# A change to a kernel

A Trainium2 kernel in raw Bass. Each change is traced through the code before it is run; then its result is given, and at the end why.

## The inputs

From the reference program:

~~~python
D_MODEL = 1024
BATCH = 1
SEQ = 512
DEPTH = 2
CTX_LEN = 256
GRID_W = 64
BLOCK = 128
WINDOW = 128
ROPE_BASE = 10000.0
EPS = 1e-6
NEG_INF = -1e30
H_A = 8
HKV_A = 2
G_A = H_A // HKV_A
HD_A = 64
SCALE_A = HD_A ** -0.5
H_B = 8
Q_LORA = 384
KV_LORA = 256
NOPE_B = 64
ROPE_B = 32
V_B = 64
SCALE_B = (NOPE_B + ROPE_B) ** -0.5
W_C = 512
CONV_K = 3
W_BRANCH = 512
IN_SIZES = (H_A * HD_A, HKV_A * HD_A, HKV_A * HD_A, W_BRANCH,
            Q_LORA, KV_LORA, ROPE_B, W_BRANCH,
            W_C, W_C, W_C, W_BRANCH,
            D_MODEL, D_MODEL, D_MODEL)
D_IN = sum(IN_SIZES)
HEAD_DIM = 64
Q_BLOCK = 128
NEG_BIG = -1e30
F_MIN = 1e-6
A_HEADS = 6
A_KV_HEADS = 2
ROPE_THETA = 10000.0
B_HEADS = 4
B_KEY_DIM = 64
B_CHUNK = 64
C_HEADS = 6
C_KV_HEADS = 2
C_BRANCHES = ((128, 1), (512, 4), (2048, 16))
D_FF = 2816
CONV_W = 3
A_W = A_HEADS * HEAD_DIM
B_W = B_HEADS * HEAD_DIM
B_K = B_HEADS * B_KEY_DIM
C_W = C_HEADS * HEAD_DIM
MIX_W = A_W + B_W + C_W
IN_W = sum(SPLITS)
def setup_inputs(seed=0):
    out = dict(first_inputs(seed))
    for name, value in second_inputs(seed + 1).items():
        if name != "x":
            out[name + "_2"] = value
    return out
def setup_inputs(seed=0):
    import zlib
    import numpy as np
    out = dict(_drawn_inputs(seed))
    spreads = {}
    factors = {'sink': 8.0,
     'g_qa': 8.0,
     'g_kva': 8.0,
     'b_ada_2': 2.681,
     'norm_g_2': 4.975,
     'a_q_norm_2': 8.0,
     'a_k_norm_2': 8.0,
     'b_out_norm_2': 8.0,
     'c_q_norm_2': 8.0,
     'c_k_norm_2': 8.0,
     'conv_b_2': 7.842}
    for name, (base, spread) in spreads.items():
        noise = np.random.default_rng([zlib.crc32(name.encode()), seed]).standard_normal(out[name].shape)
        drawn = base * np.exp(spread * noise) if base else spread * noise
        out[name] = jnp.asarray(drawn.astype(out[name].dtype))
    for name, factor in factors.items():
        out[name] = (out[name] * factor).astype(out[name].dtype)
    return out
~~~

## The kernel

This version passes the check below. Parts that the changes do not touch are left out, as marked.

~~~python
import numpy as np
import concourse.bass as bass
from concourse import mybir
from contextlib import ExitStack
F32 = mybir.dt.float32
F32R = mybir.dt.float32r
I32 = mybir.dt.int32
ALU = mybir.AluOpType
ACT = mybir.ActivationFunctionType
AX = mybir.AxisListType
P = 128
DM = 1024
KD = DM // P
SEQ = 512
CTX = 256
# ... lines 16 to 18 left out
DEPTH = 2
EPS = 1e-6
ARENA_KB = 207.75
NEG = -1e30
# ... lines 23 to 25 left out
HEADS_A, HEADS_B = 8, 8
# ... lines 27 to 64 left out
    for name, key, source, start, n in rows:
# ... lines 66 to 72 left out
VECTOR_BATCHES, COLUMN = vector_rows()
# ... lines 74 to 79 left out
def constants():
    ident = np.eye(P, dtype=np.float32)
    ones = np.ones((P, P), np.float32)
    blocks = np.kron(np.eye(2, dtype=np.float32), np.ones((64, 64), np.float32))
    def rotation(n, group):
        half = group // 2
# ... lines 86 to 102 left out
    after = np.where(k <= q, 0.0, NEG).astype(np.float32)
# ... lines 104 to 114 left out
    bias = [np.where(count > 0, -float(s) * np.abs(d) + np.log(np.maximum(count, 1)), NEG) for s in slopes]
    bias = np.concatenate(bias, 1)
# ... lines 117 to 134 left out
class Ledger:
    def __init__(self, known):
        self.known, self.events, self.count = known, {}, {}
    def up(self, sem, key=None):
# ... lines 139 to 143 left out
    def at(self, sem, key):
        if sem.name.startswith("evacuated"):
            return self.events["use", key]
        return self.known[sem.name, key] if self.known else 1
    def slot(self, key):
        return self.events["slot", key]
def program(nc, D, out, known, stop=None):
    led = Ledger(known)
    up, at = led.up, led.at
    ctx = ExitStack()
    with ctx:
        BASE = 16544
        ctx.enter_context(nc.sbuf_tensor("arena", [P, int(ARENA_KB * 256)], F32))
# ... lines 157 to 165 left out
        MA = R0 + 48
# ... lines 167 to 175 left out
        CK = RAWK + 34
        VEC = place("VEC", [P, VCOLS], CK)
        CK += VCOLS * 4 / 1024
        CONST = place("CONST", [P, 7 * P], CK)
# ... lines 180 to 183 left out
        ident, ones, blockones, rot_a, rot_32, mask_prev, mask_next = (CONST[:, i * P:(i + 1) * P] for i in range(7))
# ... lines 185 to 195 left out
        SMALL = place("SMALL", [P, 64], CK); CK += .25
        epsb = place("epsb", [P, 8], CK); CK += .0625
        NMAX = place("NMAX", [P, 48], CK); CK += .1875
# ... lines 199 to 227 left out
        KR = place("KR", [P, NT], MA + 30)
# ... lines 229 to 236 left out
        YUA = place("YUA", [P, 4, NT], MA + 33)
        SA = [place(f"SA{h}", [P, 640], MA + 51 + 2.5 * h) for h in range(2)]
        PA = [[place(f"PA{i}{h}", [P, 640], MA + 56 + 5 * i + 2.5 * h) for h in range(2)] for i in range(2)]
        PTA = [[place(f"PTA{i}{h}", [P, 640], MA + 66 + 5 * i + 2.5 * h) for h in range(2)] for i in range(2)]
        TAPE = place("TAPE", [P, 640], MA + 76)
        QS = place("QS", [P, HEADS_B, NT], MA + 48)
        KS = [place(f"KS{h}", [P, NT], MA + kb) for h, kb in enumerate((0, 3, 6, 9, 12, 15, 45))] + [KR]
# ... lines 244 to 248 left out
        PT = [[place(f"PT{i}{h}", [P, NT], MA + 18 + 6 * i + 3 * h) for h in range(2)] for i in range(2)]
# ... lines 250 to 271 left out
        VN2 = dict(a=place("VNA", [P, NXB, P], R0 + 60), c=place("VNC", [P, NXB, P], R0 + 62))
# ... lines 273 to 284 left out
        DIAG = [place(f"DIAG{i}", [P, 2 * SEQ], B0 + 48 + 4 * i) for i in range(2)]
# ... lines 286 to 295 left out
        HSUM = place("HSUM", [P, 80], R0 + 47.125)
        HINV = place("HINV", [P, 80], R0 + 47.5)
        QP = [place(f"QP{i}", [P, SEQ], R0 + 48 + 2 * i) for i in range(2)]
        KP = [place(f"KP{i}", [P, SEQ], R0 + 52 + 2 * i) for i in range(2)]
        TB2 = place("TB2", [P, SEQ], R0 + 62)
# ... lines 301 to 310 stand in the diff
        split_value = sem("split_value")
        split_high = sem("split_high")
        split_low = sem("split_low")
        norm_low = sem("norm_low")
# ... lines 315 to 331 left out
        act_out = sem("act_out")
# ... lines 333 to 335 left out
        block = ctx.enter_context(nc.Block())
        def n_dmas(loads):
            return sum({"w_kvb_v": 2, "w_out_2": 5, "w_branch_a": 2}.get(x[0], 1) for x in loads)
# ... lines 339 to 344 left out
        PAIRS = [(j, qb) for j in range(HEADS_2 // 2) for qb in range(NXB)]
        def pair_probs(eng, a, l, n, h):
            key = (a, l, n, "s")
            if h == 1 and a == "a":
                eng.wait_ge(evacuated[led.slot(key)], at(evacuated[led.slot(key)], key))
# ... lines 350 to 365 left out
        def updated_tile(eng, k, context=False):
            rows = ((0, "postc" if context else "post"), "rows")
            if k == KD - 1:
                eng.wait_ge(evacuated[led.slot(rows)], at(evacuated[led.slot(rows)], rows))
            else:
                eng.wait_ge(dve_step, at(dve_step, (0, "xc" if context else "x", k)))
        def updated_half(eng, k, p):
            rows = ((1, "post"), "rows")
            if k == KD - 1 and p == 0:
                eng.wait_ge(evacuated[led.slot(rows)], at(evacuated[led.slot(rows)], rows))
            else:
                eng.wait_ge(dve_step, at(dve_step, (1, "x", k, p)))
        def latent_probs(l, n, h):
            return PRS[probs_slot[l]][h] if n % 2 else GV[h]
# ... lines 380 to 388 left out
        def vec(name, key, i=0):
# ... lines 390 to 397 left out
        def latent_units(l):
            got = []
# ... lines 400 to 404 left out
        def window_units(l):
            got = []
# ... lines 407 to 416 left out
        def window_keys(unit):
            return sum(n for _, n in unit[2])
        def window_blocks(unit):
            return [k // P for start, n in unit[2] for k in range(start, start + n, P)]
        def window_sums(l):
            parts = []
# ... lines 423 to 476 left out
        def entry_units(norm):
            _, l, _, i = norm
# ... lines 479 to 493 left out
        def pair_sums(j):
            return psum[2 + j % 2][:, 512:1024]
        def spread_place(n):
            return psum[3 if n < 6 else 2][:, 512:1024]
# ... lines 498 to 502 left out
                return [(q[1], k[0], 0, 1), (q[3], k[2], 2, 3), (q[2], KX, 0, 2), (QX, KX, 0, 3),
                        (q[2], k[1], 1, 2), (QX, k[1], 1, 3)]
            return [(q[0], k[1], 1, 0), (q[2], k[3], 3, 2), (QX, k[2], 2, 0), (q[1], k[2], 2, 1),
                    (QX, KX, 3, 0), (q[1], KX, 3, 1)]
# ... lines 507 to 513 stand in the diff
                    if group[0] % 4 == held[0]:
                        group[0] += 1
                    g = group[0] % 4
                    group[0] += 1
                led.events["slot", key] = g
                if uses[g]:
                    pe.wait_ge(evacuated[g], uses[g])
                if other_half[g]:
                    sem, read = other_half[g]
                    pe.wait_ge(sem, at(sem, read))
# ... lines 524 to 530 stand in the diff
                led.events["use", key] = uses[g]
            def reserve(key, loads, spare=None, after=None):
                slot = ring_count() % NWS if spare is None else spare
                led.events["unit", key] = len(units)
                units.append((key, loads, True, slot, after))
                return weight_tiles(slot), sum(1 for u in units if u[2])
# ... lines 537 to 542 left out
            def channels(ps, unit, kt, c0, width, H, L, T, k0=0, first=True, last=True, stride=P, new=None,
                         midway=None, tokens0=0):
                wh, wl = unit
                spans = segs(T) if tokens0 == 0 else [(0, T)]
                for k in range(kt):
# ... lines 548 to 552 left out
                    for i, (a, b) in enumerate(((w[0], H), (w[0], L), (w[1], H))):
                        for t0, tn in spans:
                            ins = nc.tensor.matmul(ps[0:width, t0:t0 + tn], a,
                                                   b[:, k0 + k, tokens0 + t0:tokens0 + t0 + tn],
                                                   start=first and k == 0 and i == 0,
                                                   stop=last and k == kt - 1 and i == 2)
# ... lines 559 to 630 left out
            def spread_pair(ps, c, columns):
                for tb in range(2):
                    ins = nc.tensor.matmul(ps[:, c + tb * P:c + (tb + 1) * P], columns[:, tb:tb + 1].to_broadcast([P, P]),
                                           ident, start=True, stop=True)
# ... lines 635 to 842 left out
            def got(key):
                g = led.slot(key)
                pe.wait_ge(evacuated[g], at(evacuated[g], key))
# ... lines 846 to 857 left out
            def turn_vectors(b0, b1):
# ... lines 859 to 861 left out
                ins.then_inc(*up(product_ready, ("vec", b0)))
# ... lines 863 to 939 left out
            def first_layer(l):
# ... lines 941 to 943 left out
                if l == 0:
                    pe.wait_ge(vec_in, 16 * sum(vector_dmas(b) for b in VECTOR_BATCHES[1:]))
# ... lines 946 to 1062 left out
            def latent_attention(l):
                us, parts = latent_units(l), window_sums(l)
                N = len(us)
                probs_slot[l] = ring_count() % NWS
                def scores(n):
                    j, qb, keys = us[n]
                    if n and us[n - 1][0] != j or n == 0:
                        got((l, "q", j))
                        got((l, "k", j))
                        if j % 2 == 0:
                            pe.wait_ge(to_pe, at(to_pe, (l, "qr", j // 2)))
                            pe.wait_ge(pool_out, at(pool_out, (l, "empty", j // 2)))
                        if j == 0:
                            pe.wait_ge(to_pe, at(to_pe, (l, "kr", "kept")))
                    qs = slice(qb * P, (qb + 1) * P)
                    for h in range(2):
                        half, c = open_group(("B", l, n, "s", h), h), 0
                        for start, m in keys:
                            ins = nc.tensor.matmul(half[:, c:c + m], QS[:, 2 * j + h, qs], KS[2 * j + h][:, start:start + m],
                                                   start=True, stop=True)
                            c += m
                        ins.then_inc(*up(product_ready, ("B", l, n, "s", h)))
# ... lines 1085 to 1098 stand in the diff
                    o = [i for i, x in enumerate(parts) if x[0] == j and x[1] <= qb * P < x[1] + x[2]][0]
                    if o >= 2 and qb * P == parts[o][1]:
                        pe.wait_ge(act_out, at(act_out, ("B", l, "sums", o - 2)))
                    c = 512 * (o % 2) + qb * P - parts[o][1]
                    blocks = window_blocks(us[n])
                    for i, b in enumerate(blocks):
                        for h in range(2):
                            ins = nc.tensor.matmul(sums[64 * h:64 * h + 64, c:c + P],
                                                   VB[:, b, (2 * j + h) * 64:(2 * j + h + 1) * 64],
                                                   PT[n % 2][h][:, i * P:(i + 1) * P],
                                                   start=i == 0, stop=i == len(blocks) - 1)
                    ins.then_inc(*up(product_ready, ("B", l, n, "o")))
                pe.wait_ge(to_pe, at(to_pe, (l, "kr")))
                sums = open_group(("B", l, "sums"), 3)
# ... lines 1113 to 1122 left out
            def window_attention(l):
                us, parts = window_units(l), window_sums(l)
                N = len(us)
                def scores(n):
                    j, qb, keys, _ = us[n]
                    halves = [open_group(("A", l, n, "s", h), h) for h in range(2)]
                    c = 0
                    for i, (start, m) in enumerate(keys):
                        for h in range(2):
                            hs = slice(64 * h, 64 * h + 64)
                            ins = nc.tensor.matmul(halves[h][:, c:c + m], QA[hs, j, qb * P:(qb + 1) * P],
                                                   KA[hs, start:start + m], start=True, stop=True)
                            if i == len(keys) - 1:
                                ins.then_inc(*up(product_ready, ("A", l, n, "s", h)))
# ... lines 1137 to 1150 stand in the diff
                    if o >= 2 and qb * P == parts[o][1]:
                        pe.wait_ge(act_out, at(act_out, ("A", l, "sums", o - 2)))
                    c = 512 * (o % 2) + qb * P - parts[o][1]
                    blocks = window_blocks(us[n])
                    for i, b in enumerate(blocks):
                        for h in range(2):
                            hs = slice(64 * h, 64 * h + 64)
                            ins = nc.tensor.matmul(sums[hs, c:c + P], VA[:, b, hs],
                                                   PTA[n % 2][h][:, i * P:(i + 1) * P],
                                                   start=i == 0, stop=i == len(blocks) - 1)
                    ins.then_inc(*up(product_ready, ("A", l, n, "o")))
                pe.wait_ge(to_pe, at(to_pe, (l, "qa", 4)))
                sums = open_group(("A", l, "sums"), 3)
                for n in range(N + 2):
                    if n < N:
                        scores(n)
                    if n == 0:
                        got((l, "vch", 0))
                        ps = open_group((l, "va"), 2)
                        for tb in range(NTB):
                            ins = nc.tensor.transpose(ps[:, tb * P:(tb + 1) * P], VCH[:, tb * P:(tb + 1) * P], ident)
# ... lines 1172 to 1180 left out
            def spread_sums(l, b, j, T):
# ... lines 1182 to 1184 left out
                for qb in range(T // P):
                    for h in range(2):
                        c = 2 * (j * (T // P) + qb) + h
                        ins = nc.tensor.matmul(ps[64 * h:64 * h + 64, qb * P:(qb + 1) * P],
                                               inverse[:, c:c + 1].to_broadcast([P, 64]), ident, start=True, stop=True)
                ins.then_inc(*up(product_ready, (l, "yN", b, j)))
            def rotate_a(l, j):
                got((l, "qa", j))
# ... lines 1193 to 1200 left out
            def w_in2(l, name, j):
                a = name[0]
                if name in ("aq", "cq") and j < 3:
                    pieces = [IN2[name] + j * 64, IN2[name] + (j + 3) * 64]
# ... lines 1205 to 1210 left out
            def open_beside(key, unit, sem, read):
                g = led.slot(unit)
                led.events["slot", key] = g
                other_half[g] = (sem, read)
# ... lines 1215 to 1274 left out
            def head_sums(l, a, j, ps=None, c0=0):
# ... lines 1276 to 1282 left out
                ins.then_inc(*up(product_ready, ("2", l, a, j, "sum")))
            def beside_attention(l, a, n):
                if a == "a" and n in SPREADS:
# ... lines 1286 to 1289 left out
                    else:
                        pe.wait_ge(act_out, at(act_out, (a, l, "sums", 0)))
# ... lines 1292 to 1298 left out
            def pair_attention(l, a):
                def scores(n):
                    j, qb = PAIRS[n]
# ... lines 1302 to 1312 left out
                def values(n):
                    j, qb = PAIRS[n]
# ... lines 1315 to 1325 left out
                    if qb == 0 and j >= 2:
                        pe.wait_ge(act_out, at(act_out, (a, l, "sums", j - 2)))
# ... lines 1328 to 1352 left out
            def recurrence(l):
# ... lines 1354 to 1366 left out
                for s, (t, d, i) in enumerate(ITEMS):
# ... lines 1368 to 1398 left out
                    for tb in range(NXB):
                        parts = [(DIAG[td % 2], SEQ, tb, tb)]
# ... lines 1401 to 1412 left out
                last = led.slot(("2", l, "pv", 3))
# ... lines 1414 to 1421 left out
            def second_layer(l):
# ... lines 1423 to 1426 left out
                for j in range(3):
                    if j == 2:
                        pe.wait_ge(act_out, at(act_out, ("c", l, "sums", 2)))
# ... lines 1430 to 1455 left out
                last = l == DEPTH - 1
# ... lines 1457 to 1508 left out
        def _(sp):
# ... lines 1510 to 1528 left out
            for n, (key, loads, split, _, _) in enumerate(units):
                if n >= NRAW:
                    if units[n - NRAW][2]:
                        sp.wait_ge(w_low, sum(1 for i in split_units if i <= n - NRAW))
                    else:
                        sp.wait_ge(mod_summed, n - NRAW + 1 - sum(1 for i in split_units if i <= n - NRAW))
# ... lines 1535 to 1572 left out
                if key[0] == "2" and key[2:] == ("wout", 0):
                    l = key[1]
                    sp.wait_ge(product_ready, led.events[product_ready.name, ("2", l, "pv", 3)])
                    sp.dma_start(CBIAS[:, :], D["bias"][:, :]).then_inc(bias_in, 16)
# ... lines 1577 to 1581 left out
        for n, (key, loads, split, _, _) in enumerate(units):
# ... lines 1583 to 1592 left out
        def _(act):
            A = nc.scalar.activation
            def split_weights(s):
# ... lines 1596 to 1602 left out
                A(weight_tiles(units[n][3])[0][:, 0:used], RAW[n % NRAW][:, 0:used], ACT.Copy).then_inc(*up(w_high))
            ahead = make_ahead(act, split_weights)
            def ready(key):
                act.wait_ge(product_ready, at(product_ready, key))
                return psum[led.slot(key)]
            def freed(key):
                return up(evacuated[led.slot(key)], key)
            def value_is_there(n_key, source=None):
                if source:
                    act.wait_ge(evacuated[led.slot(source)], at(evacuated[led.slot(source)], source))
                else:
                    act.wait_ge(split_value, at(split_value, n_key))
            def high(n_key, H, T, source=None):
                n = at_split(n_key)
                value_is_there(n_key, source)
                A(H, GV[n % 2][:, 0:T], ACT.Copy).then_inc(*up(split_high, n_key))
# ... lines 1619 to 1634 left out
            def root_blocks(key, blocks):
                ps = ready(key)
                b0, b1 = blocks[0], blocks[-1] + 1
                A(RCOL[:, b0:b1], ps[:, b0:b1], ACT.Sqrt, bias=epsb[:, 0:1], scale=1.0 / DM).then_inc(*freed(key))
            def load_root():
                A(SMALL[:, 7:8], epsb[:, 0:1], ACT.Sqrt)
            def root(key, T, n, rstd):
                ps = ready(key)
                A(rstd[:, 0:T], ps[:, 0:T], ACT.Sqrt, bias=epsb[:, 0:1], scale=1.0 / n).then_inc(*freed(key))
            for tb in range(NTB):
                ps = ready(("xT", tb))
                A(XT[:, :, tb * P:(tb + 1) * P], ps[:, :].rearrange("p (k t) -> p k t", t=P), ACT.Copy).then_inc(
# ... lines 1647 to 1655 left out
            A(LB[:, 8:16], LB[:, 0:8], ACT.Exp).then_inc(*up(act_out, "lb_exp"))
            def latent_attention(l):
                us, parts = latent_units(l), window_sums(l)
                N = len(us)
# ... lines 1660 to 1670 stand in the diff
                            key = ("B", l, n, "s", h)
                            act.wait_ge(to_act, at(to_act, ("B", l, n, h)))
                            if n >= 2:
                                act.wait_ge(product_ready, at(product_ready, ("B", l, n - 2, "t", h)))
                            c = 2 * n + h
                            A(latent_probs(l, n, h)[:, 0:keys], psum[led.slot(key)][:, 0:keys], ACT.Exp, bias=NMAX[:, c:c + 1],
                              accum_out=RSUM[:, c:c + 1]).then_inc(*freed(key))
                    for o, (j, t0, tn, last) in enumerate(parts):
                        if last == n - 3:
                            act.wait_ge(product_ready, at(product_ready, ("B", l, last, "o")))
                            A(YUB[:, j, t0:t0 + tn], psum[3][:, 512 * (o % 2):512 * (o % 2) + tn], ACT.Copy).then_inc(
                                *(freed(("B", l, "sums")) if o == len(parts) - 1 else up(act_out, ("B", l, "sums", o))))
            def window_attention(l):
                us, parts = window_units(l), window_sums(l)
                N = len(us)
# ... lines 1686 to 1696 stand in the diff
                            key = ("A", l, n, "s", h)
                            act.wait_ge(evacuated[led.slot(key)], at(evacuated[led.slot(key)], key))
                            if n >= 2:
                                act.wait_ge(product_ready, at(product_ready, ("A", l, n - 2, "t", h)))
                            c = 2 * n + h
                            A(PA[n % 2][h][:, 0:keys], SA[h][:, 0:keys], ACT.Exp, bias=NMAX[:, c:c + 1], scale=-1.0,
                              accum_out=RSUM[:, c:c + 1]).then_inc(*up(probs_ready, ("A", l, n, h)))
                    for o, (j, t0, tn, last) in enumerate(parts):
                        if last == n - 3:
                            act.wait_ge(product_ready, at(product_ready, ("A", l, last, "o")))
                            A(YUA[:, j, t0:t0 + tn], psum[3][:, 512 * (o % 2):512 * (o % 2) + tn], ACT.Copy).then_inc(
                                *(freed(("A", l, "sums")) if o == len(parts) - 1 else up(act_out, ("A", l, "sums", o))))
                act.wait_ge(to_act, at(to_act, ("A", l, "sinks")))
                A(SMALL[:, 16:16 + 2 * N], SMALL[:, 16:16 + 2 * N], ACT.Exp).then_inc(*up(act_out, ("A", l, "sinks")))
            def merge(l, b, T):
                for j in range(4):
                    z_high(l, b, j, T)
                gates(l, b, T)
# ... lines 1715 to 1724 left out
            def gates(l, b, T):
                for m0 in range(0, KD, 2):
                    ahead((l, "wb", b, m0))
                    for m in (m0, m0 + 1):
# ... lines 1729 to 1731 left out
                        if m >= 2:
                            old = (l, "br", b, m - 2)
                            act.wait_ge(evacuated[led.slot(old)], at(evacuated[led.slot(old)], old))
# ... lines 1735 to 1739 left out
            def first_layer(l):
# ... lines 1741 to 1745 left out
                for j in range(3):
# ... lines 1747 to 1750 left out
                    A(QLRAW[:, j, 0:T], ps[:, 0:T], ACT.Copy).then_inc(*freed(key))
                    if j < 2:
                        ahead(key, 3)
                for j in range(4):
# ... lines 1755 to 1765 left out
                    A(QA[:, j, 0:T], ps[:, 0:T], ACT.Copy, scale=0.125).then_inc(*freed(key))
# ... lines 1767 to 1774 left out
                for j in range(2):
# ... lines 1776 to 1778 left out
                    A(QLRAW[:, 3 + j, :], ps[:, 0:NT], ACT.Copy).then_inc(*freed(key))
                    if j == 0:
                        root((l, "qlb"), T, 384, RSTD)
                    act.wait_ge(evacuated[led.slot(key)], at(evacuated[led.slot(key)], key))
# ... lines 1783 to 1788 left out
                A(KR[:, :], ps[:, 0:NT], ACT.Copy).then_inc(*freed(key))
# ... lines 1790 to 1795 left out
                A(KA[:, :], ps[:, 0:NT], ACT.Copy).then_inc(*freed(key))
# ... lines 1797 to 1799 left out
                A(VCH[:, :], ps[:, 0:NT], ACT.Copy).then_inc(*freed(key))
                key = (l, "va")
                ps = ready(key)
                A(VA[:, :, :].rearrange("p b v -> p (b v)"), ps[:, 0:NT], ACT.Copy).then_inc(*freed(key))
                window_attention(l)
                for t in range(2):
# ... lines 1806 to 1808 left out
                    A(QRP[:, t, 0:T], ps[:, 0:T], ACT.Copy, scale=SCALE_B).then_inc(*freed(key))
# ... lines 1810 to 1830 left out
                for tb in range(NTB):
                    key = (l, "vb", tb)
                    ps = ready(key)
                    A(VB[:, tb, :], ps[:, 0:512], ACT.Copy).then_inc(*freed(key))
# ... lines 1835 to 1837 left out
                for j in range(4):
# ... lines 1839 to 1841 left out
                    if j:
                        act.wait_ge(evacuated[led.slot((l, "uc", j - 1))],
                                    at(evacuated[led.slot((l, "uc", j - 1))], (l, "uc", j - 1)))
                    A(CU[:, 0:T], ps[:, 0:T], ACT.Copy).then_inc(*freed(key))
# ... lines 1846 to 1852 left out
                for m in range(KD):
# ... lines 1854 to 1859 left out
                    A(OUT[:, m, 0:SEQ], ps[:, 0:SEQ], ACT.Copy).then_inc(*freed(key))
                outputs_by_part()
            def outputs_by_halves():
# ... lines 1863 to 1870 left out
                def first_half(m):
                    ps = ready((1, "o", m, 0))
                    square_part(post, m, ps[:, 0:HALF], 0, HALF, dve_step)
                    A(OUTP[0][:, m, half(1)], ps[:, 0:HALF], ACT.Copy).then_inc(*freed((1, "o", m, 0)))
                def second_half(m):
                    x = ready((1, "o", m, 1))[:, 512:512 + HALF]
                    A(SECOND_SQ[m - FULL], x, ACT.Square).then_inc(*up(act_out, (post, "sq", m, 1)))
                    A(OUTP[1][:, m, half(1)], x, ACT.Copy).then_inc(*freed((1, "o", m, 1)))
# ... lines 1879 to 1905 left out
                columns(RCOL[:, 0:2], (post, 0), psum[led.slot((post, 0))], 0).then_inc(*freed((post, 0)))
# ... lines 1907 to 1915 left out
                columns(XCOL[0], (norm, 0), psum[led.slot((norm, 0))], 0).then_inc(*freed((norm, 0)))
# ... lines 1917 to 1919 left out
                columns(RCOL[:, 2:4], (post, 1), psum[0], 1000).then_inc(*up(act_out, (post, 1, "root")))
# ... lines 1921 to 1923 left out
                columns(XCOL[1], (norm, 1), psum[0], 1010).then_inc(*up(act_out, (norm, 1, "root")))
                shifted(1, 0, 1, 2, 3, 4, 5, 6, 7)
                ahead(("2", 0, "bg", 1), 0)
            def outputs_by_part():
                def context(m):
                    ps = ready((0, "oc", m))
                    A(OUT[:, m, SEQ:NT], ps[:, 0:CTX], ACT.Copy).then_inc(*freed((0, "oc", m)))
# ... lines 1931 to 1973 left out
            def end_by_halves(norm, name, splits, following):
                _, l, _, i = norm
# ... lines 1976 to 1991 left out
                A(RCOL[:, 0:2], ps[:, 0:2], ACT.Sqrt, bias=epsb[:, 0:1], scale=1.0 / DM).then_inc(*freed((norm, 0)))
# ... lines 1993 to 2014 left out
            def beside_attention(l, a, n):
                if a == "a" and n == 0:
# ... lines 2017 to 2019 left out
                    A(HSUM[:, 56:64], ps[:, 0:8], ACT.Sqrt, bias=epsb[:, 0:1], scale=1.0 / 64).then_inc(*freed(key))
                    act.wait_ge(product_ready, at(product_ready, ("2", l, "b", 1, "sum")))
# ... lines 2022 to 2032 left out
            def pair_attention(l, a):
                N = len(PAIRS)
                for n in range(N + 3):
                    beside_attention(l, a, n)
                    if 1 <= n <= N:
# ... lines 2038 to 2041 left out
                        A(PT2[(n - 1) % 2][0][:, :], ps[:, 0:512], ACT.Copy).then_inc(*freed(key))
# ... lines 2043 to 2170 left out
            def second_layer(l):
# ... lines 2172 to 2196 left out
                last = l == DEPTH - 1
# ... lines 2198 to 2216 left out
        def _(pool):
# ... lines 2218 to 2243 left out
            def first_layer(l):
# ... lines 2245 to 2259 left out
                last = len(window_units(l)) - 1
                pool.wait_ge(product_ready, at(product_ready, ("A", l, last, "o")))
                for t in range(2):
                    pool.wait_ge(w_low, led.count[w_low.name])
                    for head in range(4 * t, 4 * t + 4):
                        nc.gpsimd.memset(QS[empty_rows(head), head, 0:T], 0.0).then_inc(
# ... lines 2266 to 2356 left out
        def _(dve):
            V = nc.vector
            def ready(key):
                dve.wait_ge(product_ready, at(product_ready, key))
                return psum[led.slot(key)]
            def freed(key):
                return up(evacuated[led.slot(key)], key)
            def own(key):
                dve.wait_ge(evacuated[led.slot(key)], at(evacuated[led.slot(key)], key))
            def step(ins, key=None):
                s, _ = up(dve_step, key)
                ins.then_inc(s, 1)
                dve.wait_ge(s, led.count[s.name])
            def value(key):
# ... lines 2371 to 2374 left out
                if n >= 2:
                    done = low_done(split_n[n - 2])
                    dve.wait_ge(done, sum(1 for i in range(n - 1) if low_done(split_n[i]) is done))
# ... lines 2378 to 2409 left out
            def apply_norm(keys, x, scale, shift, rstd, H, L, T, rows=None, spans=None):
                value_of = {}
                spans = spans or [(s, t0, tn) for s, (t0, tn) in enumerate(segs(T))]
# ... lines 2413 to 2440 left out
            V.tensor_reduce(PICK[:, :], ident.rearrange("p (g r) -> p r g", g=4)[:, 0:2, :], AX.X, ALU.add).then_inc(
                *up(to_pe, "pick"))
            def keep_vectors(b0, b1):
                key = ("vec", b0)
                ps = ready(key)
                V.tensor_copy(VEC[:, b0 * P:b1 * P], ps[:, 0:(b1 - b0) * P]).then_inc(*freed(key))
# ... lines 2447 to 2487 left out
            def modulation_biases(rows):
                for chunk in completed(rows):
                    name, l, c = chunk
                    per = CHUNK // P
                    sums = SMALL[:, 64 - per:64]
                    for v in range(len(vectors_of(chunk))):
# ... lines 2494 to 2497 left out
                        V.tensor_reduce(sums, ps[:, :].rearrange("p (j t) -> p j t", t=P), AX.X, ALU.add).then_inc(
# ... lines 2499 to 2501 left out
            def first_modulation():
# ... lines 2503 to 2509 left out
                got = ps[:, 0:2 * n].rearrange("p (j v) -> p j v", v=2)
                bias = VEC[:, COLUMN["b_mod", 0]:COLUMN["b_mod", 0] + n]
                step(V.tensor_tensor(MOD1[0][:, 0:n, 0], got[:, :, 0], bias, ALU.add))
                V.tensor_tensor(MOD1[0][:, 0:n, 1], got[:, :, 1], bias, ALU.add).then_inc(*freed(key))
# ... lines 2514 to 2524 left out
            def rotate_q(l, t, T):
# ... lines 2526 to 2530 left out
                for head in range(4 * t, 4 * t + 4):
                    rows = rope_rows(head)
                    ins = V.tensor_tensor(QS[rows, head, 0:SEQ], QRP[rows, t, 0:SEQ], T1[rows, :], ALU.add)
                    if T > SEQ:
                        ins = V.tensor_copy(QS[rows, head, SEQ:T], QRP[rows, t, SEQ:T])
# ... lines 2536 to 2541 left out
            def pair_gate(l, b, j, T):
                key = (l, "yN", b, j)
                sz, yu = merged(b)[2][j % 2], (YUA, YUB)[b]
                ps = ready(key)
                own((l, Z1[b], j))
                if j == 0:
                    own(("AB"[b], l, "sums"))
# ... lines 2549 to 2553 left out
            def latent_attention(l):
                us = latent_units(l)
                N = len(us)
                for n in range(N + 1):
                    if n < N:
                        keys = window_keys(us[n])
                        for h in range(2):
                            ps = ready(("B", l, n, "s", h))
                            V.tensor_reduce(NMAX[:, 2 * n + h:2 * n + h + 1], ps[:, 0:keys], AX.X, ALU.max,
# ... lines 2563 to 2573 stand in the diff
                V.reciprocal(RINVB[:, 0:2 * N], RSUM[:, 0:2 * N]).then_inc(*up(to_pe, ("B", l, "inv")))
            def window_attention(l):
                us = window_units(l)
                N, nq = len(us), tokens(l) // P
# ... lines 2578 to 2582 left out
                for n in range(N + 1):
                    if n < N:
                        j, qb, _, tape = us[n]
                        keys = window_keys(us[n])
                        for h in range(2):
# ... lines 2588 to 2590 left out
                                dve.wait_ge(probs_ready, at(probs_ready, ("A", l, n - 1, h)))
                            low = l * HEADS_A + j + 4 * h
                            V.tensor_tensor_reduce(SA[h][:, 0:keys], ps[:, 0:keys], TAPE[:, tape:tape + keys], -1.0,
                                                   NSINK[:, low:low + 1], ALU.add, ALU.min,
# ... lines 2595 to 2605 stand in the diff
                extra = SMALL[:, 16:16 + 2 * N]
                V.tensor_tensor(extra.rearrange("p (j q h) -> p j q h", q=nq, h=2),
                                NMAX[:, 0:2 * N].rearrange("p (j q h) -> p j q h", q=nq, h=2),
                                sink.rearrange("p (h j o) -> p j o h", h=2, o=1).to_broadcast([P, 4, nq, 2]),
# ... lines 2610 to 2643 left out
            def first_layer(l):
# ... lines 2645 to 2705 left out
                for j in range(4):
# ... lines 2707 to 2712 left out
                    spans = [(0, SEQ, 1)] + ([(SEQ, CTX, SEQ + 3)] if T == NT else [])
# ... lines 2714 to 2786 left out
            def norm_scale(norm):
                _, l, _, i = norm
# ... lines 2789 to 2800 left out
            def apply_half(norm, p, stride, between):
                _, l, _, i = norm
# ... lines 2803 to 2868 left out
            def beside_attention(l, a, n):
# ... lines 2870 to 2890 left out
                elif a == "c" and n in (1, 2, 3):
# ... lines 2892 to 2894 left out
                    dve.wait_ge(act_out, at(act_out, ("a", l, "sums", n - 1)))
                    V.tensor_tensor(gv[:, 0:SEQ], spread_place(n), YU2[:, n - 1, :], ALU.mult).then_inc(*valued(key))
            def pair_attention(l, a):
                N = len(PAIRS)
                for n in range(N + 1):
                    if n < N:
                        j, qb = PAIRS[n]
# ... lines 2902 to 3036 left out
            def second_layer(l):
# ... lines 3038 to 3082 left out
                last = l == DEPTH - 1
# ... lines 3084 to 3119 left out
def kernel(**inputs):
# ... lines 3121 to 3131 left out
    _, counts = build({})
    nc, _ = build(counts)
    r = run(nc, [arrays], core_ids=[0])
    return np.asarray(r.results[0]["out"]).reshape(1, SEQ, DM)
~~~

## The check

Each version is built for the chip and then run in the instruction-level simulator with its race detector on. The run must end, and the outputs must be finite and agree with the reference within bounds. A version can fail by a data race, a semaphore race, a deadlock, NaN or inf, wrong values, a read of memory that it has not written, or a refusal by the build. The simulator fills memory that was never written with NaN and refuses most reads of bytes that still belong to an earlier tile. The race detector takes semaphore waits and drains, with what follows from them, as order. Queue order serves between TensorE's matmuls and transposes, except in the row-tile case below; on another engine it does not order a compute instruction's write after an earlier compute instruction's read, whatever the distance. It also counts as data races, when nothing orders them, two engines on one PSUM bank and 32-partition quadrant, reads included; two matmuls from different row tiles of one tiling mode into one bank and quadrant; and two Pool instructions in which different Q7 cores both read or both write the same 16 partitions, the cores being counted from each operand's start partition. A wait on an engine's compute instruction covers its earlier compute instructions. Most reads of SBUF or PSUM bytes last written under another tensor's name are refused, padding included.

## Change 1, to the kernel above

~~~diff
--- before.py
+++ after.py
@@ -301,10 +301,15 @@
         OSQ = QP
         SZ2 = [place(f"SZ2{i}", [P, SEQ], R0 + 56 + 2 * i) for i in range(2)]
         psum = [ctx.enter_context(nc.psum_tensor(f"ps{g}", [P, 1024], F32)) for g in range(4)]
+        def turned_pieces(h, blocks):
+            pieces = [(0, (2, 4)[h], psum[2][:, 512 * h:512 * h + 512], 0, min(blocks, 4))]
+            if blocks > 4:
+                pieces.append((1, (4, 2)[h], psum[2][:, 512 * (1 - h):512 * (1 - h) + 512], 4, blocks - 4))
+            return pieces
         def sem(name):
             return ctx.enter_context(nc.semaphore(name))
         product_ready = sem("product_ready")
-        evacuated = [sem(f"evacuated{g}") for g in range(4)]
+        evacuated = [sem(f"evacuated{g}") for g in range(5)]
         loaded = [sem(f"loaded{i}") for i in range(NRAW)]
         w_high = sem("w_high")
         w_low = sem("w_low")
@@ -507,7 +512,7 @@
         @block.tensor
         def _(pe):
             group, held = [0], [None]
-            uses, other_half = [0] * 4, [None] * 4
+            uses, other_half = [0] * 5, [None] * 5
             raw_n, gemm_n = [0], [0]
             def open_group(key, g=None):
                 if g is None:
@@ -524,7 +529,7 @@
                     other_half[g] = None
                 uses[g] += 1
                 led.events["use", key] = uses[g]
-                return psum[g]
+                return psum[g] if g < 4 else None
             def share_group(key, g):
                 led.events["slot", key] = g
                 uses[g] += 1
@@ -1085,14 +1090,17 @@
                 def transposes(n, h):
                     key = ("B", l, n, "s", h)
                     pe.wait_ge(evacuated[led.slot(key)], at(evacuated[led.slot(key)], key))
-                    ps = open_group(("B", l, n, "t", h), 2)
-                    for b in range(window_keys(us[n]) // P):
-                        ins = nc.tensor.transpose(ps[:, b * P:(b + 1) * P], latent_probs(l, n, h)[:, b * P:(b + 1) * P], ident)
+                    for piece, g, ps, b0, blocks in turned_pieces(h, window_keys(us[n]) // P):
+                        open_group(("B", l, n, "t", h, piece), g)
+                        for b in range(blocks):
+                            ins = nc.tensor.transpose(ps[:, b * P:(b + 1) * P],
+                                                      latent_probs(l, n, h)[:, (b0 + b) * P:(b0 + b + 1) * P], ident)
                     ins.then_inc(*up(product_ready, ("B", l, n, "t", h)))
                 def values(n):
                     j, qb, keys = us[n]
                     for h in range(2):
-                        got(("B", l, n, "t", h))
+                        for piece in turned_pieces(h, window_keys(us[n]) // P):
+                            got(("B", l, n, "t", h, piece[0]))
                     if n == 0:
                         for tb in range(NTB):
                             got((l, "vb", tb))
@@ -1137,14 +1145,17 @@
                         c += m
                 def transposes(n, h):
                     pe.wait_ge(probs_ready, at(probs_ready, ("A", l, n, h)))
-                    ps = open_group(("A", l, n, "t", h), 2)
-                    for b in range(window_keys(us[n]) // P):
-                        ins = nc.tensor.transpose(ps[:, b * P:(b + 1) * P], PA[n % 2][h][:, b * P:(b + 1) * P], ident)
+                    for piece, g, ps, b0, blocks in turned_pieces(h, window_keys(us[n]) // P):
+                        open_group(("A", l, n, "t", h, piece), g)
+                        for b in range(blocks):
+                            ins = nc.tensor.transpose(ps[:, b * P:(b + 1) * P],
+                                                      PA[n % 2][h][:, (b0 + b) * P:(b0 + b + 1) * P], ident)
                     ins.then_inc(*up(product_ready, ("A", l, n, "t", h)))
                 def values(n):
                     j, qb, keys, _ = us[n]
                     for h in range(2):
-                        got(("A", l, n, "t", h))
+                        for piece in turned_pieces(h, window_keys(us[n]) // P):
+                            got(("A", l, n, "t", h, piece[0]))
                     if n == 0:
                         got((l, "va"))
                     o = [i for i, x in enumerate(parts) if x[0] == j and x[1] <= qb * P < x[1] + x[2]][0]
@@ -1660,11 +1671,12 @@
                 for n in range(N + 3):
                     if 1 <= n <= N:
                         key = ("B", l, n - 1, "t", 0)
-                        keys = window_keys(us[n - 1])
-                        ps = ready(key)
+                        act.wait_ge(product_ready, at(product_ready, key))
                         if n >= 3:
                             act.wait_ge(product_ready, at(product_ready, ("B", l, n - 3, "o")))
-                        A(PT[(n - 1) % 2][0][:, 0:keys], ps[:, 0:keys], ACT.Copy).then_inc(*freed(key))
+                        for piece, _, ps, b0, blocks in turned_pieces(0, window_keys(us[n - 1]) // P)[::-1]:
+                            A(PT[(n - 1) % 2][0][:, b0 * P:(b0 + blocks) * P], ps[:, 0:blocks * P], ACT.Copy).then_inc(
+                                *freed(key + (piece,)))
                     if n < N:
                         keys = window_keys(us[n])
                         for h in range(2):
@@ -1686,11 +1698,12 @@
                 for n in range(N + 3):
                     if 1 <= n <= N:
                         key = ("A", l, n - 1, "t", 0)
-                        keys = window_keys(us[n - 1])
-                        ps = ready(key)
+                        act.wait_ge(product_ready, at(product_ready, key))
                         if n >= 3:
                             act.wait_ge(product_ready, at(product_ready, ("A", l, n - 3, "o")))
-                        A(PTA[(n - 1) % 2][0][:, 0:keys], ps[:, 0:keys], ACT.Copy).then_inc(*freed(key))
+                        for piece, _, ps, b0, blocks in turned_pieces(0, window_keys(us[n - 1]) // P)[::-1]:
+                            A(PTA[(n - 1) % 2][0][:, b0 * P:(b0 + blocks) * P], ps[:, 0:blocks * P], ACT.Copy).then_inc(
+                                *freed(key + (piece,)))
                     if n < N:
                         keys = window_keys(us[n])
                         for h in range(2):
@@ -2563,11 +2576,12 @@
                                             negate=True).then_inc(*up(to_act, ("B", l, n, h)))
                     if n >= 1:
                         key = ("B", l, n - 1, "t", 1)
-                        keys = window_keys(us[n - 1])
-                        ps = ready(key)
+                        dve.wait_ge(product_ready, at(product_ready, key))
                         if n >= 3:
                             dve.wait_ge(product_ready, at(product_ready, ("B", l, n - 3, "o")))
-                        V.tensor_copy(PT[(n - 1) % 2][1][:, 0:keys], ps[:, 0:keys]).then_inc(*freed(key))
+                        for piece, _, ps, b0, blocks in turned_pieces(1, window_keys(us[n - 1]) // P)[::-1]:
+                            V.tensor_copy(PT[(n - 1) % 2][1][:, b0 * P:(b0 + blocks) * P], ps[:, 0:blocks * P]).then_inc(
+                                *freed(key + (piece,)))
                     if n < N:
                         modulation_rows(attention_rows(l, n))
                 own(("B", l, N - 1, "s", 1))
@@ -2595,11 +2609,12 @@
                                                    NMAX[:, 2 * n + h:2 * n + h + 1]).then_inc(*freed(key))
                     if n >= 1:
                         key = ("A", l, n - 1, "t", 1)
-                        keys = window_keys(us[n - 1])
-                        ps = ready(key)
+                        dve.wait_ge(product_ready, at(product_ready, key))
                         if n >= 3:
                             dve.wait_ge(product_ready, at(product_ready, ("A", l, n - 3, "o")))
-                        V.tensor_copy(PTA[(n - 1) % 2][1][:, 0:keys], ps[:, 0:keys]).then_inc(*freed(key))
+                        for piece, _, ps, b0, blocks in turned_pieces(1, window_keys(us[n - 1]) // P)[::-1]:
+                            V.tensor_copy(PTA[(n - 1) % 2][1][:, b0 * P:(b0 + blocks) * P], ps[:, 0:blocks * P]).then_inc(
+                                *freed(key + (piece,)))
                     if n < N:
                         modulation_rows(attention_rows(l, n, True))
                 own(("A", l, N - 1, "s", 1))
~~~

### Trace

1. Hunks in order.
 - `turned_pieces(h, blocks)`: for h=0, piece 0 is (group 2, `psum[2]` columns 0:512) and piece 1 is (group 4, columns 512:1024). For h=1 the groups and halves swap. Piece 0 holds up to 4 blocks, piece 1 the rest.
 - `evacuated` grows to 5 semaphores; `uses` and `other_half` grow to 5. `open_group` returns None for group 4.
 - Tensor `transposes` in B and A: one `open_group` per piece, one `product_ready` increment per (n, h). `values` waits for each piece.
 - Scalar copies of h=0 and Vector copies of h=1, in A and B: the same `product_ready` wait, then a copy per piece in reverse order, each incrementing the piece's `evacuated`.

2. Shapes. `psum[2]` is [128, 1024] F32, 4 KiB per partition, two 2 KiB banks. Columns 0:512 are one bank and 512:1024 the other. `PT` is [P, NT], and with 512 + 256 tokens NT is 768, so at most 6 blocks: pieces of 4 and 2. `PTA` is 640 wide, so at most 5 blocks: 4 and 1. A 2-block unit has one piece. Destination slices `b0 * P:(b0 + blocks) * P` are 0:512 and 512:768 (or 512:640), which together cover `keys`. Source slices `(b0 + b) * P` match, and destinations `b * P` inside a piece stay in the bank. Every transpose writes one bank.

3. Do names resolve? Tensor's block is built first and sets `("slot", key)` and `("use", key)` for `("B", l, n, "t", h, piece)`. Scalar and Vector use `key + (piece,)` with the same `turned_pieces` arguments, so `led.slot` finds them. `at` treats any name starting with "evacuated" by use number, and `evacuated4` qualifies. The key without a piece is still given to `up(product_ready, ...)`, and the readers changed from `ready(key)`, which needed its slot, to a plain wait. Nothing printed asks the old key's slot. `ps` from the None return is not used, since the call's result is dropped.

4. First trip in B with 6 blocks, counting from group 2 use u and group 4 use v.
 - `transposes(0, 0)`: opens group 2 after `evacuated[2] >= u`, use u+1, four transposes into bank 0. Opens group 4 after `evacuated[4] >= v`, use v+1, two into bank 1. The increment sits on the last transpose; Tensor completes matmuls in program order, as the Trainium skill's page on TensorE states, so both pieces are covered.
 - Scalar waits for that, copies piece 1 (bank 1, `evacuated[4]` = v+1), then piece 0 (bank 0, `evacuated[2]` = u+1).
 - `transposes(0, 1)`: opens group 4 after v+1, writes four blocks in bank 1 while Scalar may still read bank 0. Is that a bank conflict? The Trainium skill's PSUM page makes collisions a matter of bank and quadrant; the banks differ. Then group 2 after u+1, two blocks into bank 0: Scalar has finished it.
 - Vector copies piece 1 (bank 0, u+2), then piece 0 (bank 1, v+2).

5. Middle trip: `transposes(1, 0)` needs u+2 before bank 0 and v+2 before bank 1, both from Vector. Each group has one open use at a time, so Scalar's and Vector's increments of one semaphore are separated by a Tensor wait and a Tensor write. With 2 blocks, group 2 is used only by h=0 and group 4 only by h=1; each chain still waits for its own previous reader. No wait can be met by a different increment.

6. Can Scalar and Vector meet in a bank? Scalar reads bank 1 only for (n, 0, 1); Vector reads it for (n, 1, 0) after Tensor's group 4 open, which awaited Scalar. Bank 0 is symmetrical. Other pairs are in different banks, so this question is settled by `pe.wait_ge(evacuated[g], uses[g])`.

7. Group 2 is also opened whole. `open_group((l, "va"), 2)` writes columns up to 768 in both banks, yet waits only on `evacuated[2]`. Could it overwrite unread group 4 data? It comes at n == 0, before any transposes of that attention. Earlier attention ended with `values(N-1)`, whose `got(("B", l, n, "t", h, piece[0]))` waits for every piece of both halves, group 4 included. In reverse, may group 4's first open overtake Scalar's read of va? `transposes(0, 0)` opens group 2 before any group 4 open, and so awaits `evacuated[2]` for va. Openers after the attention likewise follow `values(N-1)` on Tensor.

8. Could an opener of whole group 2 stand inside the loop, for the modulation sums? `modulation_biases` on Vector reads `ps[:, :]`, but its group and Tensor's side, as well as the ends of both attention loops, are left out. This cannot be decided from the printed lines, which show only va there.

9. Destination hazards. `PT[(n - 1) % 2]` was last read by `values(n-3)`; Scalar and Vector still wait for ("o", n-3) ahead of both piece copies. `values` reads `PT` after waits on both pieces, hence after both writes. Scalar's Exp into `latent_probs(l, n, h)` and `PA` still waits for `product_ready` of ("t", n-2, h), set by the last transpose of both pieces.

10. Lost orders. Formerly h=1 transposes awaited Scalar's full copy of h=0. For short units they no longer do. Does Vector's first write of `PT[0][1]` over older bytes rely on it? `product_ready` of (0, "t", 1) still follows Scalar's Exp for h=1, by the `evacuated` wait in B and `probs_ready` in A. That Exp precedes Scalar's copy and covers Scalar's earlier instructions. Nothing older is released.

11. Deadlock? Tensor at loop n has done scores(n) before transposes(n-1), as the Vector and Scalar loops expect. Group 4's wait in `transposes(m, 0)` is for Vector's copy of m-1, which needs only scores(m) and `product_ready` of (m-1, "t", 1), both issued earlier. Group 4's wait in `transposes(m, 1)` is for Scalar's copy of (m, 0), whose `product_ready` was already raised. Scalar's ("o", n-3) was issued a trip earlier. No cycle.

12. Legality: F32 transposes to PSUM, copies from PSUM to SBUF on Scalar and Vector, no GPSIMD in PSUM. One further semaphore; the Trainium skill gives 256 per core and the total in use is not printed.

13. Weighing: the printed uses keep one owner per bank at each time. The riskiest new access is the h=1 write in bank 1 while Scalar reads bank 0, or a whole-bank-pair opener of group 2. The first is closed by the split of groups by bank, the second by `values` awaiting every piece. The residual risk is an unprinted opener inside the loops. The forecast is a pass.

Verdict before the run: it passes the check (chance of passing: 77 in 100).

### Result

The version passed the check. It also gave the right result on a Trainium2 chip.

## Why change 1 passed

A near version failed with a data race:

~~~text
PsumBankConflict: PSUM bank conflict (core 0): PE WRITE(ps) and the earlier DVE READ(ps) both use PSUM bank 5, partitions 0-31, and nothing orders them: the earlier instruction is DVE instruction #102 and engine PE is only synchronized with DVE instructions through #101.
Prior Instruction I-25518 : DVE TensorCopy wait:S[product_ready]>=41 out=[dt.float32@PTA01_135_set:[[640, 128], [1, 512]]] in=[dt.float32@ps_set+2688:[[4096, 128], [1, 512]]]  update:S[evacuated4]++1
[cut]
~~~

From that version to this one (the hunks that bear on the fault; 6 others are left out):

~~~diff
--- before.py
+++ after.py
@@ -301,22 +301,9 @@
         OSQ = QP
         SZ2 = [place(f"SZ2{i}", [P, SEQ], R0 + 56 + 2 * i) for i in range(2)]
-        PS = ctx.enter_context(nc.psum_tensor("ps", [P, 4096], F32))
-        psum = [PS[:, 1024 * g:1024 * (g + 1)] for g in range(4)]
-        TURNED = dict(A=[PS[:, 2048:2688], PS[:, 2688:3328]], B=[PS[:, 1536:2304], PS[:, 2304:3072]])
-        TURNED_GROUP = (2, 4)
-        def window_sum_tile(l, o):
-            return PS[:, 3328:3584] if l == 0 and o % 2 else PS[:, 3584:4096]
-        def score_start(h, keys):
-            return (1536 - keys) * h
-        def score_tile(h, keys):
-            c = score_start(h, keys)
-            return PS[:, c:c + keys]
-        def score_pieces(spans, h):
-            c, pieces = score_start(h, sum(m for _, m in spans)), []
-            for start, m in spans:
-                while m:
-                    n = min(m, 512 - c % 512)
-                    pieces.append((c, start, n))
-                    c, start, m = c + n, start + n, m - n
+        psum = [ctx.enter_context(nc.psum_tensor(f"ps{g}", [P, 1024], F32)) for g in range(4)]
+        def turned_pieces(h, blocks):
+            pieces = [(0, (2, 4)[h], psum[2][:, 512 * h:512 * h + 512], 0, min(blocks, 4))]
+            if blocks > 4:
+                pieces.append((1, (4, 2)[h], psum[2][:, 512 * (1 - h):512 * (1 - h) + 512], 4, blocks - 4))
             return pieces
         def sem(name):
@@ -1156,20 +1146,21 @@
                 def transposes(n, h):
                     pe.wait_ge(probs_ready, at(probs_ready, ("A", l, n, h)))
-                    open_group(("A", l, n, "t", h), TURNED_GROUP[h])
-                    ps = TURNED["A"][h]
-                    for b in range(window_keys(us[n]) // P):
-                        ins = nc.tensor.transpose(ps[:, b * P:(b + 1) * P], PA[n % 2][h][:, b * P:(b + 1) * P], ident)
+                    for piece, g, ps, b0, blocks in turned_pieces(h, window_keys(us[n]) // P):
+                        open_group(("A", l, n, "t", h, piece), g)
+                        for b in range(blocks):
+                            ins = nc.tensor.transpose(ps[:, b * P:(b + 1) * P],
+                                                      PA[n % 2][h][:, (b0 + b) * P:(b0 + b + 1) * P], ident)
                     ins.then_inc(*up(product_ready, ("A", l, n, "t", h)))
                 def values(n):
                     j, qb, keys, _ = us[n]
                     for h in range(2):
-                        got(("A", l, n, "t", h))
+                        for piece in turned_pieces(h, window_keys(us[n]) // P):
+                            got(("A", l, n, "t", h, piece[0]))
                     if n == 0:
                         got((l, "va"))
                     o = [i for i, x in enumerate(parts) if x[0] == j and x[1] <= qb * P < x[1] + x[2]][0]
-                    back = 1 if l else 2
-                    if o >= back and qb * P == parts[o][1]:
-                        pe.wait_ge(act_out, at(act_out, ("A", l, "sums", o - back)))
-                    sums, c = window_sum_tile(l, o), qb * P - parts[o][1]
+                    if o >= 2 and qb * P == parts[o][1]:
+                        pe.wait_ge(act_out, at(act_out, ("A", l, "sums", o - 2)))
+                    c = 512 * (o % 2) + qb * P - parts[o][1]
                     blocks = window_blocks(us[n])
                     for i, b in enumerate(blocks):
@@ -1708,10 +1699,10 @@
                     if 1 <= n <= N:
                         key = ("A", l, n - 1, "t", 0)
-                        keys = window_keys(us[n - 1])
                         act.wait_ge(product_ready, at(product_ready, key))
-                        ps = TURNED["A"][0]
                         if n >= 3:
                             act.wait_ge(product_ready, at(product_ready, ("A", l, n - 3, "o")))
-                        A(PTA[(n - 1) % 2][0][:, 0:keys], ps[:, 0:keys], ACT.Copy).then_inc(*freed(key))
+                        for piece, _, ps, b0, blocks in turned_pieces(0, window_keys(us[n - 1]) // P)[::-1]:
+                            A(PTA[(n - 1) % 2][0][:, b0 * P:(b0 + blocks) * P], ps[:, 0:blocks * P], ACT.Copy).then_inc(
+                                *freed(key + (piece,)))
                     if n < N:
                         keys = window_keys(us[n])
@@ -2619,10 +2610,10 @@
                     if n >= 1:
                         key = ("A", l, n - 1, "t", 1)
-                        keys = window_keys(us[n - 1])
                         dve.wait_ge(product_ready, at(product_ready, key))
-                        ps = TURNED["A"][1]
                         if n >= 3:
                             dve.wait_ge(product_ready, at(product_ready, ("A", l, n - 3, "o")))
-                        V.tensor_copy(PTA[(n - 1) % 2][1][:, 0:keys], ps[:, 0:keys]).then_inc(*freed(key))
+                        for piece, _, ps, b0, blocks in turned_pieces(1, window_keys(us[n - 1]) // P)[::-1]:
+                            V.tensor_copy(PTA[(n - 1) % 2][1][:, b0 * P:(b0 + blocks) * P], ps[:, 0:blocks * P]).then_inc(
+                                *freed(key + (piece,)))
                     if n < N:
                         modulation_rows(attention_rows(l, n, True))
~~~

The place most easily broken is `psum[2]`, the bank pair that holds the transposes. The transposes of one unit's h=0 may start while Vector still copies the previous unit's h=1. Here, for the transposed pieces, each of groups 2 and 4 owns one 512-column half of `psum[2]`. A piece crossing to the other half opens that half's own group, so `pe.wait_ge(evacuated[g], uses[g])` waits for whichever engine last read a transposed piece in that bank.

The near version tied a group to h instead of a bank: `TURNED_GROUP = (2, 4)`. Its window tiles were `PS[:, 2048:2688]` and `PS[:, 2688:3328]`. Bank 5 is columns 2560 to 3071, so both tiles lay partly in it. The message's read is 512 columns from `ps_set+2688`, in banks 5 and 6, with `evacuated4` as its increment. The printed part of the message does not show which PE write it was. Likely it is the fifth h=0 block of the next unit, columns 2560 to 2687, which waited on `evacuated[2]`, Scalar's release, and not on Vector's #102.

The rule comes from the check as stated and from the message: two engines on one bank and quadrant need an order, whatever the columns. The Trainium skill's page on PSUM says the same of the chip, where such a collision raises an error and can give wrong data.

The trace in hindsight. The forecast was right. Steps 4 to 6 decided it: pieces follow banks, and each bank's next writer awaits its last reader.

Step 6's "Scalar reads bank 1 only for (n, 0, 1)" is too strong: Scalar's copy of va, `ps[:, 0:NT]`, also reads that bank, and it is step 7 that orders it.

Step 11 is false twice. Vector's copy "needs only scores(m) and `product_ready`": from m = 3 it also awaits ("o", m-3), and in A the reduction ahead of it awaits `probs_ready` of m-1. "Group 4's wait in `transposes(m, 1)` is for Scalar's copy of (m, 0)" holds only above 4 blocks; at 4 or fewer it is for Vector's copy of m-1. Neither makes a cycle, as those come from earlier trips.

Steps 7, 8 and 11 rested on left-out loop ends and openers. The pass settles step 8's opener and step 12's semaphore total for this run.

To carry over. When PSUM tiles read by different engines are packed across 2 KiB banks, list the banks of every tile and check that each writer waits for the last reader of each bank it touches, not only of its own tile.
